# A change to a kernel

A Trainium2 kernel in Tile for eight cores. Each change is traced through the code before it is run; then its result is given, and at the end why.

## The inputs

From the reference program:

~~~python
D_MODEL = 1024
BATCH = 1
SEQ = 2048
DEPTH = 1
DEC_BATCH = 1
DEC_SEQ = 256
PAST_LEN = 128
DA_HEADS = 4
DA_HEAD_DIM = 64
DA_V_DIM = 2 * DA_HEAD_DIM
DA_WIDTH = DA_HEADS * DA_V_DIM
RW_WIDTH = D_MODEL - DA_WIDTH
RW_HEAD = 64
RW_HEADS = RW_WIDTH // RW_HEAD
DECAY_LORA = 64
ICLR_LORA = 64
GATE_LORA = 128
D_FF = 4 * D_MODEL
ROPE_THETA = 10000.0
Q_BLOCK = 128
NORM_EPS = 1e-6
LN_X_EPS = 64e-5
DA_QK_COLS = DA_HEADS * 2 * DA_HEAD_DIM
DA_COLS = 2 * DA_QK_COLS + DA_WIDTH
RW_COLS = 3 * RW_WIDTH + DECAY_LORA + ICLR_LORA + GATE_LORA
IN_COLS = DA_COLS + RW_COLS
kernel_name = "hymba_diffattn_birwkv7_encoder"
_first_inputs = setup_float32
_narrow_inputs = setup_float32
~~~

The reference program's inputs, by name, type and shape, before any split over the cores:

~~~text
x_prompt: bfloat16 [1, 2048, 1024]
x_sample: bfloat16 [1, 256, 1024]
norm1_g: bfloat16 [1, 1024]
w_in: bfloat16 [1, 1024, 3328]
q_norm_g: bfloat16 [1, 64]
k_norm_g: bfloat16 [1, 64]
lam_q1: bfloat16 [1, 64]
lam_k1: bfloat16 [1, 64]
lam_q2: bfloat16 [1, 64]
lam_k2: bfloat16 [1, 64]
subln_g: bfloat16 [1, 128]
mu_prev: bfloat16 [1, 1792]
mu_next: bfloat16 [1, 1792]
w0: bfloat16 [1, 2, 512]
w_up: bfloat16 [1, 2, 64, 512]
a0: bfloat16 [1, 2, 512]
a_up: bfloat16 [1, 2, 64, 512]
g_up: bfloat16 [1, 128, 512]
k_k: bfloat16 [1, 512]
k_a: bfloat16 [1, 512]
r_k: bfloat16 [1, 8, 64]
ln_x_g: bfloat16 [1, 512]
ln_x_b: bfloat16 [1, 512]
w_out: bfloat16 [1, 1024, 1024]
norm2_g: bfloat16 [1, 1024]
w_ff1: bfloat16 [1, 1024, 4096]
w_ff2: bfloat16 [1, 4096, 1024]
~~~

## The kernel

This version passes the check below. Parts that the changes do not touch are left out, as marked.

~~~python
import math
from contextlib import ExitStack
import numpy as np
import concourse.bass as bass
from concourse import mybir
from concourse.kernels.custom_comms.mesh import (
    tile_mesh_allgather_device,
    tile_mesh_alltoall_device,
)
F32 = mybir.dt.float32
BF = mybir.dt.bfloat16
FH = mybir.dt.float16
AF = mybir.ActivationFunctionType
OP = mybir.AluOpType
AX = mybir.AxisListType
GROUPS = [list(range(8))]
SHARD = ("core_a", "core_b", "hbm")
CDEC = math.exp(-0.5)
T = 2304
SEGS = [(0, 512), (512, 512), (1024, 512), (1536, 512), (2048, 256)]
def input_shard_spec():
    return {}
# ... lines 23 to 56 left out
def kernel(tc, ins, outs, dbg=None):
# ... lines 58 to 61 left out
    def dump(name, ap):
        if dbg is not None:
            dbg(nc, name, ap)
# ... lines 65 to 69 left out
    V = nc.vector
    A = nc.scalar
    G = nc.gpsimd
    PE = nc.tensor
    SY = nc.sync
    PEE = mybir.EngineType.PE
    E2 = (slice(0, 64), slice(64, 128))
    base = es.enter_context(tc.tile_pool(name="base", bufs=1))
    psum = es.enter_context(tc.tile_pool(name="psum", bufs=1, space=bass.MemoryType.PSUM))
    def ps(tag, dt=F32, n=512):
        nb = {"s": 3, "pv": 1, "ra": 2, "rb": 2}[tag]
        return psum.tile([128, n], dt, tag=tag, bufs=nb, name="ps_" + tag)
    early = tc.alloc_tile_pool(name="early", bufs=1, side="right")
    am = tc.alloc_tile_pool(name="am", bufs=1)
    mid = tc.alloc_tile_pool(name="mid", bufs=1)
    e0 = tc.alloc_tile_pool(name="e0", bufs=1)
    xp = e0.tile([128, 2, 1024], BF, name="xp")
    xs = e0.tile([38, 1024], BF, name="xs")
# ... lines 88 to 93 left out
    g1b = e0.tile([128, 1024], BF, name="g1b")
# ... lines 95 to 97 left out
    cfh = base.tile([128, 256], FH, name="cfh")
    SY.dma_start(out=cfh[:], in_=cfh_d[:, :])
    for j, (src, off) in enumerate(
        (
            (x_pr, (p128 + 2047) % 2048),
# ... lines 103 to 108 left out
    ):
        SY.dma_start(out=xs[32 + j : 33 + j, :], in_=src[bass.ds(off, 1), :])
    perm = cfh[:, 0:128]
    idh = cfh[:, 128:256]
    colb = base.tile([128, 16], BF, name="colb")
    colb2 = base.tile([128, 4], BF, name="colb2")
    V.memset(colb[:, 0:5], 0.0)
    hmk = base.tile([128, 6], F32, name="hmk")
    with nc.allow_non_contiguous_dma("columns"):
        SY.dma_start(out=hmk[:], in_=hm_d[bass.ds(pid, 1), :].partition_broadcast(128))
        for j, nm in ((1, "mu_prev"), (2, "mu_next")):
            src = ins[nm][0]
            SY.dma_start(out=colb2[:, j - 1 : j + 2 : 2], in_=src[1536:1792].rearrange("(j c) -> c j", j=2))
    w = ins["w_in"][0]
    def wload(name, parts, pool=None):
        n = sum(p[1] for p in parts)
        t_ = (pool or early).tile([128, 8, n], BF, name=name)
        o = 0
        for off, c in parts:
            SY.dma_start(out=t_[:, :, o : o + c], in_=w[:, bass.ds(off, c)].rearrange("(k p) c -> p k c", p=128))
            o += c
        return t_
# ... lines 131 to 135 left out
    with nc.allow_non_contiguous_dma("columns"):
        for j, nm in ((1, "mu_prev"), (2, "mu_next")):
            src = ins[nm][0]
            for h in range(2):
                SY.dma_start(out=colb[E2[h], j : j + 1], in_=src[bass.ds(p64 + 512 * h, 64)].unsqueeze(1))
            SY.dma_start(out=colb[0:64, j + 2 : j + 3], in_=src[bass.ds(p64 + 1024, 64)].unsqueeze(1))
        for d in range(2):
            SY.dma_start(out=colb[E2[d], 9:10], in_=ins["w0"][0][d][bass.ds(p64, 64)].unsqueeze(1))
# ... lines 144 to 149 left out
    colf = base.tile([128, 32], F32, name="colf")
# ... lines 151 to 161 left out
    wup = base.tile([128, 2, 64], BF, name="wup")
    SY.dma_start(out=wup[0:64, :, :], in_=ins["w_up"][0][:, :, bass.ds(p64, 64)].rearrange("d r c -> r d c"))
    SY.dma_start(out=wup[64:128, :, :], in_=ins["a_up"][0][:, :, bass.ds(p64, 64)].rearrange("d r c -> r d c"))
    cbf = base.tile([128, 128 + 128 + 64 + 640 + 512], BF, name="cbf")
# ... lines 166 to 171 left out
    rope = early.tile([128, 2, 2048], FH, name="rope")
    SY.dma_start(out=rope[:], in_=cs_d[:, :, :])
    gup = base.tile([128, 64], BF, name="gup")
    SY.dma_start(out=gup[:], in_=ins["g_up"][0][:, bass.ds(p64, 64)])
    lnb_ = base.tile([128, 2, 64], BF, name="lnb_")
    SY.dma_start(out=lnb_[:, 0, :], in_=ins["ln_x_g"][0][bass.ds(p64, 64)].partition_broadcast(128))
    SY.dma_start(out=lnb_[:, 1, :], in_=ins["ln_x_b"][0][bass.ds(p64, 64)].partition_broadcast(128))
    lamb = base.tile([128, 4, 64], BF, name="lamb")
    for j, nm in enumerate(("lam_q1", "lam_k1", "lam_q2", "lam_k2")):
        SY.dma_start(out=lamb[:, j, :], in_=ins[nm][0].partition_broadcast(128))
    def cf(j, r=slice(0, 128)):
        return colf[r, j : j + 1]
    A.preload_act_table_set("natural_log_exp_and_others")
    def rs_pow(out, in_, epsj, rows=slice(0, 128), tmp=None):
        tmp = out if tmp is None else tmp
        A.activation(out=tmp, in_=in_, func=AF.Ln, bias=cf(epsj, rows))
        A.activation(out=out, in_=tmp, func=AF.Exp, scale=-0.5)
    def sigm(out, in_):
        A.activation(out=in_, in_=in_, func=AF.Ln, bias=1.0)
        A.activation(out=out, in_=in_, func=AF.Exp, scale=-1.0)
    hTA = early.tile([128, 8, 8, 128], FH, name="hTA")
    hTB = early.tile([128, 8, 8, 128], FH, name="hTB")
    hTs = early.tile([128, 8, 256], FH, name="hTs")
    hmA = e0.tile([128, 8, 128], FH, name="hmA")
    hmB = e0.tile([128, 8, 128], FH, name="hmB")
    hmS = e0.tile([128, 8, 32], FH, name="hmS")
    hmC = e0.tile([128, 8, 6], FH, name="hmC")
    hb = e0.tile([128, 3, 1024], FH, name="hb")
    st = e0.tile([128, 8], F32, name="st")
    sqj = e0.tile([128, 1024], F32, name="sqj")
    def norm_tile(ti):
        n = 128 if ti < 2 else 38
        src = xp[:, ti, :] if ti < 2 else xs[:]
        A.activation(out=sqj[:n, :], in_=src, func=AF.Square, scale=1.0 / 32, accum_out=st[:n, ti : ti + 1])
        rs_pow(st[:n, 3 + ti : 4 + ti], st[:n, ti : ti + 1], 21, slice(0, n))
        V.scalar_tensor_tensor(out=hb[:n, ti, :], in0=src, scalar=st[:n, 3 + ti : 4 + ti], in1=g1b[:n, :], op0=OP.mult, op1=OP.mult)
        for q in range(2):
            pt = ps(("ra", "rb")[q], FH, 4 * n)
            for k in range(4):
                PE.transpose(pt[:, k * n : k * n + n], hb[:n, ti, (q * 4 + k) * 128 : (q * 4 + k + 1) * 128], idh[:n, :n])
            ks = slice(q * 4, q * 4 + 4)
            pv = pt[:].rearrange("p (k n) -> p k n", k=4)
            cp = V.tensor_copy if q == 0 else A.copy
            if ti == 0:
                cp(out=hmA[:, ks, :], in_=pv)
            elif ti == 1:
                cp(out=hmB[:, ks, :], in_=pv)
            else:
                cp(out=hmS[:, ks, :], in_=pv[:, :, 0:32])
                cp(out=hmC[:, ks, :], in_=pv[:, :, 32:38])
    norm_tile(0)
    tile_mesh_allgather_device(tc, hTA[:], hmA[:], "R p k f -> S p R k f", replica_groups=GROUPS)
# ... lines 224 to 226 left out
    def mucoef(a, b):
        V.tensor_copy(out=colf[:, 1 + 2 * a : 1 + 2 * b], in_=colb2[:] if a == 2 else colb[:, 1:5])
        V.tensor_tensor(out=colf[:, 16 + a : 16 + b], in0=colf[:, 1 + 2 * a : 1 + 2 * b : 2], in1=colf[:, 2 + 2 * a : 2 + 2 * b : 2], op=OP.add)
        V.tensor_scalar(out=colf[:, 16 + a : 16 + b], in0=colf[:, 16 + a : 16 + b], scalar1=-1.0, scalar2=1.0, op0=OP.mult, op1=OP.add)
    mucoef(2, 4)
    mucoef(0, 2)
    V.tensor_copy(out=colf[:, 0:1], in_=colb[:, 0:1])
    V.tensor_copy(out=colf[:, 9:14], in_=colb[:, 9:14])
    V.tensor_scalar(out=colf[0:64, 0:1], in0=colf[0:64, 0:1], scalar1=0.125, scalar2=None, op0=OP.mult)
    V.tensor_scalar(out=colf[:, 9:11], in0=colf[:, 9:11], scalar1=-1.0, scalar2=None, op0=OP.mult)
    V.tensor_scalar(out=colf[:, 20:21], in0=colf[:, 12:13], scalar1=-1.0, scalar2=1.0, op0=OP.mult, op1=OP.add)
    lg = mid.tile([128, 8, 2, 292], FH, name="lg")
    ml = e0.tile([128, 2, 292], FH, name="ml")
    zl = e0.tile([128, 2, 296], FH, name="zl")
    G.memset(zl[:], 0.0)
    for j in range(2):
        pt = ps("s")
# ... lines 244 to 248 left out
        V.tensor_tensor(out=zl[:, j, 0:261:130], in0=pt[:, 288:291], in1=hmk[:, 0:3], op=OP.mult)
        V.tensor_tensor(out=zl[:, j, 129:260:130], in0=pt[:, 291:293], in1=hmk[:, 3:5], op=OP.mult)
        V.tensor_tensor(out=zl[:, j, 293:294], in0=pt[:, 293:294], in1=hmk[:, 5:6], op=OP.mult)
        m_ = ml[:, j, :]
        jj = 2 + j
        V.tensor_scalar(out=m_, in0=zl[:, j, 1:293], scalar1=cf(16 + jj), scalar2=None, op0=OP.mult)
        V.scalar_tensor_tensor(out=m_, in0=zl[:, j, 0:292], scalar=cf(1 + 2 * jj), in1=m_, op0=OP.mult, op1=OP.add)
        V.scalar_tensor_tensor(out=m_, in0=zl[:, j, 2:294], scalar=cf(2 + 2 * jj), in1=m_, op0=OP.mult, op1=OP.add)
        le = e0.tile([128, 292], F32, tag="le", name="le")
        if j == 0:
            A.activation(out=le[0:64, :], in_=ml[0:64, 0, :], func=AF.Exp, scale=2.0)
            sigm(le[0:64, :], le[0:64, :])
            V.tensor_scalar(out=ml[0:64, 0, :], in0=le[0:64, :], scalar1=-2.0, scalar2=1.0, op0=OP.mult, op1=OP.add)
        else:
            A.activation(out=le[:], in_=m_, func=AF.Exp, scale=-1.0)
# ... lines 264 to 266 left out
    dm = mid.tile([128, 6, 128], FH, name="dm")
# ... lines 268 to 274 left out
    dv = mid.tile([64, 3, 64], FH, name="dv")
    for q in range(3):
        cc_ = (17, 3, 4)[q]
        V.tensor_scalar(out=dv[:, q, :], in0=idh[0:64, 0:64], scalar1=colf[0:64, cc_ : cc_ + 1], scalar2=None, op0=OP.mult)
    Z = {}
    for nm, rows in (("rk", 128), ("v", 64)):
        Z[nm] = mid.tile([rows, 2312], FH, name="z_" + nm)
        for c in (0, 2050, 2308):
            G.memset(Z[nm][:, c : c + 2], 0.0)
    gss = mid.tile([128, 256], FH, name="gss")
    vt = mid.tile([128, 18, 64], BF, name="vt")
    qaug = am.tile([128, T], FH, name="qaug")
    kaug = am.tile([128, T], FH, name="kaug")
# ... lines 288 to 290 left out
    vda = am.tile([128, 18, 130], BF, name="vda")
    G.memset(vda[:, :, 128:129], 1.0)
    y0 = mid.tile([128, 18, 64], BF, name="y0")
    reff = mid.tile([128, T], BF, name="reff")
    pq_ = mid.tile([128, 36, 192], BF, name="pq_")
    V.memset(pq_[:, :, 0:128], 0.0)
    gS = mid.tile([128, 36], F32, name="gS")
    bon = mid.tile([128, 18], F32, name="bon")
    zal = mid.tile([128, 36, 64], BF, name="zal")
    zst = mid.tile([128, 36, 64], BF, name="zst")
    oa = [base.tile([128, 8, 128], BF, name="oa%d" % t) for t in range(2)]
    orw = base.tile([128, 8, 2, 64], BF, name="orw")
    osm = base.tile([32, 8, 192], BF, name="osm")
    osw = base.tile([128, 2, 64], BF, name="osw")
    e0.release()
    pp = tc.alloc_tile_pool(name="pp", bufs=1)
    el = tc.alloc_tile_pool(name="el", bufs=1)
    tr = tc.alloc_tile_pool(name="tr", bufs=1)
    def as_seg(ap, i):
        return ap.rearrange("p (r f) -> p r f", r=4) if i < 4 else ap
    def seg_rhs(i, k):
        if i < 2:
            return hTA[:, 4 * i : 4 * i + 4, k, :]
        if i < 4:
            return hTB[:, 4 * i - 8 : 4 * i - 4, k, :]
        return hTs[:, k, :]
    def seg_l(i, rows):
        if i < 2:
            return lg[rows, 4 * i : 4 * i + 4, 0, 0:128]
        if i < 4:
            return lg[rows, 4 * i - 8 : 4 * i - 4, 0, 130:258]
        return lg[rows, :, 0, 260:292]
    def proj(wt, i, n, m, tag="s"):
        pt = ps(tag)
        for k in range(8):
            PE.matmul(as_seg(pt[:m, :n], i), wt[:, k, :], seg_rhs(i, k), start=(k == 0), stop=(k == 7))
        return pt
    def zoff(i):
        return 2 + SEGS[i][0] + (2 if i == 4 else 0)
    def inproj(i):
        s0, n = SEGS[i]
        for j, (nm, wt, m) in enumerate((("rk", w_rk, 128), ("v", w_vv, 64))):
            pt = proj(wt, i, n, m, ("ra", "rb")[j])
            A.copy(out=Z[nm][:, zoff(i) : zoff(i) + n], in_=pt[:m, :n])
    QB = 1
    def qkproj(i):
        s0, n = SEGS[i]
        pq = proj(w_qk, i, n, 128)
        sq = early.tile([128, 512], BF, tag="qsqk", name="qsqk", bufs=QB)
        A.activation(out=sq[:, :n], in_=pq[:, :n], func=AF.Square, scale=0.125)
        pss = ps("pv")
        PE.matmul(pss[:, :n], bd1, sq[:, :n], start=True, stop=True)
        lnv = early.tile([128, 512], F32, tag="qyr", name="qyr", bufs=QB)
        rs_pow(lnv[:, :n], pss[:, :n], 21)
        xn = early.tile([128, 512], FH, tag="qxn", name="qxn", bufs=QB)
        V.scalar_tensor_tensor(out=xn[:, :n], in0=pq[:, :n], scalar=cf(0), in1=lnv[:, :n], op0=OP.mult, op1=OP.mult)
# ... lines 347 to 349 left out
        t1 = early.tile([128, 512], FH, tag="qkk", name="qkk", bufs=QB)
        V.tensor_tensor(out=t1[:, :n], in0=pr[:, :n], in1=rope[:, 1, r0 : r0 + n], op=OP.mult)
        G.tensor_tensor(out=xn[:, :n], in0=xn[:, :n], in1=rope[:, 0, r0 : r0 + n], op=OP.mult)
        V.tensor_tensor(out=t1[:, :n], in0=t1[:, :n], in1=xn[:, :n], op=OP.add)
        SY.dma_start(out=qaug[0:64, s0 : s0 + n], in_=t1[0:64, :n])
        SY.dma_start(out=kaug[0:64, s0 : s0 + n], in_=t1[64:128, :n])
    def vproj(i):
        b0 = SEGS[i][0] // 128
        nb = SEGS[i][1] // 128
        pt = ps(("ra", "rb")[i % 2])
        for b in range(nb):
            for k in range(8):
# ... lines 362 to 369 left out
    def tt(nm, dt=FH, n=512, bufs=None):
        return el.tile([128, n], dt, tag=nm, name=nm, bufs=bufs)
    def elem(i):
# ... lines 373 to 375 left out
        N = slice(0, n)
# ... lines 377 to 389 left out
        V.tensor_copy(out=r2[:, N], in_=pr_[:, N])
# ... lines 391 to 401 left out
        lc = tt("lc", F32)
        V.tensor_tensor_scan(out=lc[:, N], data0=rst[:, N], data1=sg[:, N], initial=0.0, op0=OP.mult, op1=OP.add)
        lo, hi = (0, 32) if i < 4 else (32, 36)
        A.activation(out=gS[0:64, c0 : c0 + nch], in_=lc[0:64, 63:n:64], func=AF.Exp, scale=-CDEC)
# ... lines 406 to 410 left out
        V.tensor_tensor(out=lc[64:128, N], in0=lc[64:128, N], in1=sg[64:128, N], op=OP.subtract)
# ... lines 412 to 422 left out
        V.tensor_tensor(out=ea[:, N], in0=er[:, N], in1=ew[:, N], op=OP.mult)
        kk = tt("kk")
        V.scalar_tensor_tensor(out=kk[:, N], in0=k2[:, N], scalar=cf(11), in1=lnk[:, N], op0=OP.mult, op1=OP.mult)
        ak = tt("ak")
        V.tensor_scalar(out=ak[:, N], in0=a_[:, N], scalar1=cf(12), scalar2=cf(20), op0=OP.mult, op1=OP.add)
        V.tensor_tensor(out=ak[:, N], in0=ak[:, N], in1=k2[:, N], op=OP.mult)
        V.tensor_tensor(out=a_[:, N], in0=a_[:, N], in1=kk[:, N], op=OP.mult)
        pb = tt("pb", BF)
        G.tensor_tensor(out=pb[:, N], in0=r2[:, N], in1=ak[:, N], op=OP.mult)
        ra = tr.tile([128, 2, n], BF, tag="RA%d" % i, name="RA")
        bt = tr.tile([128, n], BF, tag="Bt%d" % i, name="Bt")
        kt = tr.tile([128, n], BF, tag="Kt%d" % i, name="Kt")
        V.tensor_tensor(out=ra[:, 1, N], in0=kk[:, N], in1=ea[:, N], op=OP.mult)
        V.tensor_tensor(out=bt[:, N], in0=a_[:, N], in1=ek[:, N], op=OP.mult)
        V.tensor_tensor(out=kt[:, N], in0=ak[:, N], in1=ek[:, N], op=OP.mult)
        V.tensor_tensor(out=ra[:, 0, N], in0=r2[:, N], in1=er[:, N], op=OP.mult)
        nb = n // 128
        b0 = s0 // 128
        pv_ = ps("pv")
        for b in range(nb):
            for q in range(3):
# ... lines 444 to 448 left out
        V.tensor_copy(out=bon[:, b0 : b0 + nb], in_=pv_[:, 256 : 256 + nb])
        return ra, bt, kt
    evac_n = [0]
    def evac(out, in_):
        evac_n[0] += 1
        if evac_n[0] % 8 in (1, 4, 6):
            V.tensor_copy(out=out, in_=in_)
        else:
            A.copy(out=out, in_=in_)
    def rwbatch(groups):
        st_ = []
        for ng, i, gi, (ra, bt, kt) in groups:
            st_.append(dict(n=ng % 4, i=i, gi=gi, ra=ra, bt=bt, kt=kt, gb=SEGS[i][0] // 128 + gi * 2))
        def scores(g):
            ra, bt, kt = g["ra"], g["bt"], g["kt"]
            t_ = g["n"]
            g["RH"] = tr.tile([128, 2, 2, 128], BF, tag="RH%d" % t_, name="RH")
            g["TK"] = tr.tile([128, 2, 2, 2, 64], BF, tag="TK%d" % t_, name="TK")
            g["S"] = tr.tile([128, 2, 2, 192], BF, tag="S%d" % t_, name="Sb")
            g["X"] = [tr.tile([128, 2, 192], BF, tag="L%d1%d" % (t_, d), name="Xb") for d in range(2)]
            for d in range(2):
                G.tensor_copy(out=g["X"][d][:, :, 128:192], in_=i64.unsqueeze(1).broadcast_to([128, 2, 64]))
            for bi in range(2):
                lb = g["gi"] * 2 + bi
                tok = slice(lb * 128, lb * 128 + 128)
                for d in range(2):
                    sc = ps(("ra", "rb")[d])
                    dr = E2[d]
                    for e in range(2):
                        ch = slice(lb * 128 + e * 64, lb * 128 + e * 64 + 64)
                        er = E2[e]
                        PE.matmul(sc[er, :].rearrange("p (a b) -> p a b", a=2)[:, :, 0:64], bt[dr, ch], ra[dr, :, ch], start=True, stop=True)
                        PE.matmul(sc[er, 64:192].rearrange("p (a b) -> p a b", a=2), kt[dr, ch], ra[dr, :, ch], start=True, stop=True)
                        PE.matmul(sc[er, 192:256], ra[dr, 1, ch], bt[dr, ch], start=True, stop=True)
                    V.tensor_tensor(out=g["X"][d][:, bi, 0:128], in0=sc[:, 192:320], in1=mask[d][:, 192:320], op=OP.mult)
                    V.tensor_tensor(out=g["S"][:, bi, d, :], in0=sc[:, 0:192], in1=mask[d][:, 0:192], op=OP.mult)
                pt = ps("ra", BF, 1024)
                PE.transpose(pt[:, 0:128], ra[:, 1, tok], idb)
                PE.transpose(pt[:, 128:256], bt[:, tok], idb)
                PE.transpose(pt[:, 256:384], kt[:, tok], idb)
# ... lines 489 to 497 left out
        def makv(g):
            bk = [ps("ra"), ps("rb")]
            for bi in range(2):
                for d in range(2):
                    for e in range(2):
                        er = E2[e]
                        PE.matmul(bk[e][er, (bi * 2 + d) * 64 : (bi * 2 + d) * 64 + 64], g["S"][er, bi, d, 128:192], vt[er, g["gb"] + bi, :], start=True, stop=True)
            for e in range(2):
                er = E2[e]
                evac(g["RH"][er, :, :, 64:128], bk[e][er, 0:256].rearrange("p (b d c) -> p b d c", b=2, d=2))
        def level(g, lv):
            wd = (192, 192, 192, 192, 128, 64)[lv]
            cur = g["cur"]
            bk = [ps("ra"), ps("rb")]
            nx = [tr.tile([128, 2, 192], BF, tag="L%d%d%d" % (g["n"], lv % 2, p), name="Lv") for p in range(2)]
            with tc.manual_schedule(engines={PEE}):
                for bi in range(2):
                    for u in range(2):
                        for p in range(2):
                            d, e = (u, p) if lv % 2 == 0 else (p, u)
                            X, XT, TT_, XTT = cur[bi, d, e]
# ... lines 519 to 541 left out
        def tx(g):
            bk = [ps("ra"), ps("rb")]
            for bi in range(2):
                for d in range(2):
                    for e in range(2):
                        er = E2[e]
                        PE.matmul(bk[e][er, (bi * 2 + d) * 128 : (bi * 2 + d) * 128 + 128], g["cur"][bi, d, e], g["RH"][er, bi, d, :], start=True, stop=True)
            g["WU"] = tr.tile([128, 2, 2, 128], BF, tag="WU%d" % g["n"], name="WU")
            for e in range(2):
                er = E2[e]
                evac(g["WU"][er, :, :, :], bk[e][er, 0:512].rearrange("p (b d c) -> p b d c", b=2, d=2))
        def pqy(g):
            bk = [ps("ra"), ps("rb")]
            S, wu, TK, gb, i, gi, ra = g["S"], g["WU"], g["TK"], g["gb"], g["i"], g["gi"], g["ra"]
            with tc.manual_schedule(engines={PEE}):
                for bi in range(2):
# ... lines 558 to 578 left out
            for e in range(2):
                for d in range(2):
# ... lines 581 to 587 left out
                    evac(dst, bk[e][dr, 128:384].rearrange("p (q s c) -> p s q c", q=2, s=2))
                rr = ra[:, 0, gi * 256 : gi * 256 + 256].rearrange("p (b f) -> p b f", b=2)[:, :, e * 64 : e * 64 + 64]
                ro = reff[:, gb * 128 : gb * 128 + 256].rearrange("p (b f) -> p b f", b=2)[:, :, e * 64 : e * 64 + 64]
                V.tensor_tensor(out=ro, in0=bk[e][:, 0:128].rearrange("p (b f) -> p b f", b=2), in1=rr, op=OP.add)
                er = E2[e]
                evac(y0[er, gb : gb + 2, :], bk[e][er, 384:512].rearrange("p (b c) -> p b c", b=2))
# ... lines 594 to 597 left out
    def chain(lo, hi, a, b):
        if a == lo:
            G.memset(zst[:, lo, :], 0.0)
        for s in range(a, b):
            pz = ps("ra")
            with tc.manual_schedule(engines={PEE}):
                PE.matmul(pz[:, 0:64], idb, pq_[:, s, 128:192], start=True, stop=False)
                PE.matmul(pz[:, 0:64], pq_[:, s, 0:128], zst[:, s, :], start=False, stop=True)
            V.tensor_scalar(out=zst[:, s + 1, :], in0=pz[:, 0:64], scalar1=gS[:, s : s + 1], scalar2=None, op0=OP.mult)
    def align(lo, hi, a, b):
        V.tensor_copy(out=zal[0:64, a:b, :], in_=zst[0:64, a:b, :])
        r0 = lo + hi - 1 - a
        r1 = lo + hi - 1 - b
        rev = slice(r0, None if r1 < 0 else r1, -1)
        A.copy(out=zal[64:128, a:b, :], in_=zst[64:128, rev, :])
    def post(b0, nb, pp):
        pz = ps("rb")
        pg = ps("ra")
        for b in range(nb):
            for e in range(2):
# ... lines 618 to 623 left out
                lh = lg[:, b0 + b - 8, 1, 130:258]
            else:
                lh = gss[:, b * 128 : b * 128 + 128]
            PE.matmul(pg[:, b * 64 : b * 64 + 64], lh, gup[:], start=True, stop=True)
        bs = slice(b0, b0 + nb)
        N = slice(0, nb)
        def t3(nm, dt):
            return pp.tile([128, 4, 64], dt, tag=nm, name=nm)
        def bc(ap):
            return ap.unsqueeze(2).broadcast_to([128, nb, 64])
        def bc2(ap):
            return ap.unsqueeze(1).broadcast_to([128, nb, 64])
        y = t3("py", F32)
        V.tensor_tensor(out=y[:, N, :], in0=pz[:, : nb * 64].rearrange("p (b c) -> p b c", c=64), in1=y0[:, bs, :], op=OP.add)
        s_ = pp.tile([128, 32], F32, tag="pst", name="pst")
        V.tensor_reduce(out=s_[:, 0:nb], in_=y[:, N, :], axis=AX.X, op=OP.add)
        V.tensor_scalar(out=s_[:, 0:nb], in0=s_[:, 0:nb], scalar1=1.0 / 64, scalar2=None, op0=OP.mult)
        V.tensor_tensor(out=y[:, N, :], in0=y[:, N, :], in1=bc(s_[:, 0:nb]), op=OP.subtract)
        y2 = t3("py2", F32)
        A.activation(out=y2[:, N, :], in_=y[:, N, :], func=AF.Square, scale=0.125)
        V.tensor_reduce(out=s_[:, 8 : 8 + nb], in_=y2[:, N, :], axis=AX.X, op=OP.add)
        rs_pow(s_[:, 16 : 16 + nb], s_[:, 8 : 8 + nb], 23)
        V.tensor_tensor(out=y2[:, N, :], in0=y[:, N, :], in1=bc(s_[:, 16 : 16 + nb]), op=OP.mult)
        V.tensor_tensor(out=y2[:, N, :], in0=y2[:, N, :], in1=bc2(lnb_[:, 0, :]), op=OP.mult)
        vb = t3("pvb", F32)
        G.tensor_tensor(out=vb[:, N, :], in0=vt[:, bs, :], in1=bc(bon[:, bs]), op=OP.mult)
        G.tensor_tensor(out=vb[:, N, :], in0=vb[:, N, :], in1=bc2(lnb_[:, 1, :]), op=OP.add)
        V.tensor_tensor(out=y2[:, N, :], in0=y2[:, N, :], in1=vb[:, N, :], op=OP.add)
        oo = orw[:, b0 % 8 : b0 % 8 + nb, b0 // 8, :] if b0 < 16 else osw[:]
        V.tensor_tensor(out=oo, in0=pg[:, : nb * 64].rearrange("p (b c) -> p b c", c=64), in1=y2[:, N, :], op=OP.mult)
        if b0 == 16:
            for b in range(2):
                for s4 in range(4):
                    SY.dma_start(out=osm[:, b * 4 + s4, 128:192], in_=osw[s4 * 32 : s4 * 32 + 32, b, :])
    tl = {}
    def hp(f, *args):
        with tc.high_priority():
            return f(*args)
    inproj(0)
    inproj(1)
    qkproj(0)
    vproj(0)
    qkproj(1)
    vproj(1)
    inproj(2)
    inproj(3)
    tl[0] = hp(elem, 0)
    qkproj(2)
    vproj(2)
    tl[3] = hp(elem, 3)
    qkproj(3)
    vproj(3)
    inproj(4)
    G.tensor_copy(out=gss[:].rearrange("p (r f) -> p r f", r=8), in_=lg[:, :, 1, 260:292])
    qkproj(4)
    vproj(4)
    for i in (4, 1, 2):
        tl[i] = hp(elem, i)
    early.release()
    wo_p = tc.alloc_tile_pool(name="wo_p", bufs=1, side="right")
    w_o = wo_p.tile([128, 8, 1024], BF, name="w_o")
    SY.dma_start(out=w_o[:], in_=ins["w_out"][0].rearrange("(k p) c -> p k c", p=128))
    rp = [wo_p.tile([128, 8, 128], BF, name="rp%d" % t) for t in range(2)]
    rrw = wo_p.tile([128, 8, 2, 64], BF, name="rrw")
    rsm = wo_p.tile([32, 8, 192], BF, name="rsm")
    attp = tc.alloc_tile_pool(name="attp", bufs=1, side="right")
    def attn(q0, nq, k0, nk, kb0):
        nqb = nq // 128
        nkc = (nk + 511) // 512
        kc = min(nk, 512)
        nkt = nk // 128
        st = {}
        def p1(qb, c):
            if not st:
                st["mx"] = attp.tile([128, 4, 4], F32, tag="mx", name="mx", bufs=2)
            pt = ps("s")
            PE.matmul(pt[:, :kc], qaug[:, q0 + qb * 128 : q0 + qb * 128 + 128], kaug[:, k0 + c * 512 : k0 + c * 512 + kc], start=True, stop=True)
            V.tensor_reduce(out=st["mx"][:, qb, c : c + 1], in_=pt[:, :kc], axis=AX.X, op=OP.max)
        def p1e():
            nmh = attp.tile([128, 4], FH, tag="nmh", name="nmh", bufs=2)
            V.tensor_reduce(out=nmh[:, :nqb], in_=st["mx"][:, :nqb, :nkc], axis=AX.X, op=OP.max, negate=True)
            pm = ps("pv")
            for qb in range(nqb):
                PE.matmul(pm[64:65, qb * 128 : qb * 128 + 128], nmh[:, qb : qb + 1], idh, start=True, stop=True)
            A.copy(out=qaug[64:65, q0 : q0 + nq], in_=pm[64:65, :nq])
        def p2(k):
            if k == 0:
                st["P"] = attp.tile([128, 16, 512], BF, tag="P", name="P", bufs=2)
            pt = ps("s")
            PE.matmul(pt[:, :nq], kaug[:, k0 + k * 128 : k0 + k * 128 + 128], qaug[:, q0 : q0 + nq], start=True, stop=True)
            A.activation(out=st["P"][:, k, :nq], in_=pt[:, :nq], func=AF.Exp)
        ql = 128 if nk > 256 else 32
        def pv(qi):
            po = ps("pv")
            for k in range(nkt):
                PE.matmul(po[:ql, 0:129], st["P"][:, k, qi * ql : qi * ql + ql], vda[:, kb0 + k, 0:129], start=(k == 0), stop=(k == nkt - 1))
            rc = attp.tile([128, 1], F32, tag="rc", name="rc", bufs=4)
            V.reciprocal(out=rc[:ql, :], in_=po[:ql, 128:129])
            qb = q0 // 128 + qi
            oo = oa[qb // 8][:, qb % 8, :] if nk > 256 else osm[:, qi, 0:128]
            A.activation(out=oo, in_=po[:ql, 0:128], func=AF.Copy, scale=rc[:ql, :])
        return (
            [lambda qb=qb, c=c: p1(qb, c) for qb in range(nqb) for c in range(nkc)],
            p1e,
            [lambda k=k: p2(k) for k in range(nkt)],
            [lambda qi=qi: pv(qi) for qi in range(nq // ql)],
        )
    sa = attn(2048, 256, 2048, 256, 16)
    ga = [attn(g * 512, 512, 0, 2048, 0) for g in range(4)]
    def att_prog():
        for f in sa[0] + [sa[1]] + sa[2] + sa[3]:
            f()
        yield
        for j, f in enumerate(ga[0][0]):
            f()
            if j % 2 == 1:
                yield
        ga[0][1]()
        for g in range(4):
            for j in range(16):
                ga[g][2][j]()
                if g < 3:
                    ga[g + 1][0][j]()
                if g > 0 and j in (1, 3, 5, 7):
                    ga[g - 1][3][j // 2]()
                if j == 15 and g < 3:
                    ga[g + 1][1]()
                if j == 8 and g == 2:
                    tile_mesh_alltoall_device(tc, rp[0][:], oa[0][:], "R p S c -> S p R c", replica_groups=GROUPS)
                yield
        for f in ga[3][3]:
            f()
    ap_ = att_prog()
    def att(n):
        for _ in range(n):
            next(ap_, None)
    order = [(0, 0), (3, 1), (0, 1), (3, 0), (4, 0), (1, 0), (2, 1), (1, 1), (2, 0)]
    start = [0, 1, 3, 5, 10, 11, 13, 15, 20]
    after = {
        1: [(chain, 0, 32, 0, 4)],
        3: [(chain, 0, 32, 4, 8)],
        4: [(chain, 32, 36, 32, 35), (align, 32, 36, 32, 36), (post, 16, 2, pp)],
        6: [(chain, 0, 32, 8, 12)],
        8: [(chain, 0, 32, 12, 24), (align, 0, 32, 8, 24), (post, 4, 4, pp), (post, 8, 4, pp), (chain, 0, 32, 24, 31), (align, 0, 32, 0, 8), (align, 0, 32, 24, 32)],
    }
    progs = {}
    for step in range(30):
        for gidx, (i, gi) in enumerate(order):
            k = step - start[gidx]
            if k < 0 or k >= 10:
                continue
            if k == 0:
                progs[gidx] = rwbatch([(gidx, i, gi, tl[i])])[0]
            hp(progs[gidx][k])
            if k == 9:
                for a_ in after.get(gidx, ()):
                    hp(*a_)
        if step >= 2:
            att(3)
    with tc.high_priority():
        post(0, 4, pp)
        post(12, 4, pp)
    tr.release()
    el.release()
    pp.release()
    mid.release()
    tile_mesh_alltoall_device(tc, rsm[:], osm[:], "R p S c -> S p R c", replica_groups=GROUPS)
    tile_mesh_alltoall_device(tc, rrw[:], orw[:], "R p S t c -> S p R t c", replica_groups=GROUPS)
    att(100)
    tile_mesh_alltoall_device(tc, rp[1][:], oa[1][:], "R p S c -> S p R c", replica_groups=GROUPS)
    wf = tc.alloc_tile_pool(name="wf", bufs=1)
    x1 = wf.tile([128, 3, 1024], F32, name="x1")
    h2T = wf.tile([128, 8, 288], FH, name="h2T")
    u2 = wf.tile([128, 32, 288], BF, name="u2")
    xr = wf.tile([128, 3, 1024], BF, name="xr")
    g2b = wf.tile([128, 1024], BF, name="g2b")
    sub = wf.tile([128, 128], BF, name="sub")
    sm = wf.tile([128, 64], F32, name="sm")
    SY.dma_start(out=sub[:], in_=ins["subln_g"][0].partition_broadcast(128))
    SY.dma_start(out=xr[:, 0, :], in_=x_pr[bass.ds(p128, 128), :])
    SY.dma_start(out=xr[:, 1, :], in_=x_pr[bass.ds(p128 + 1024, 128), :])
    SY.dma_start(out=xr[0:32, 2, :], in_=x_sm[bass.ds(p32, 32), :])
    SY.dma_start(out=g2b[:], in_=ins["norm2_g"][0].partition_broadcast(128))
    G.tensor_scalar(out=sub[:], in0=sub[:], scalar1=0.8, scalar2=None, op0=OP.mult)
    lamt = wf.tile([128, 2, 64], F32, name="lamt")
    V.tensor_tensor(out=lamt[:, 0, :], in0=lamb[:, 0, :], in1=lamb[:, 1, :], op=OP.mult)
    V.tensor_tensor(out=lamt[:, 1, :], in0=lamb[:, 2, :], in1=lamb[:, 3, :], op=OP.mult)
    lams = wf.tile([128, 4], F32, name="lams")
    V.tensor_reduce(out=lams[:, 0:2], in_=lamt[:], axis=AX.X, op=OP.add)
    A.activation(out=lams[:, 0:2], in_=lams[:, 0:2], func=AF.Exp)
    V.tensor_tensor(out=lams[:, 2:3], in0=lams[:, 1:2], in1=lams[:, 0:1], op=OP.subtract)
    V.tensor_scalar(out=lams[:, 2:3], in0=lams[:, 2:3], scalar1=0.2, scalar2=None, op0=OP.subtract)
    neglam = lams[:, 2:3]
    wf1 = tc.alloc_tile_pool(name="wf1", bufs=1)
    wch = []
    def wdma(o, i_):
        d = SY.dma_start(out=o, in_=i_)
        if len(wch) >= 2:
            tc.add_manual_dep(d.ins, wch[-2].ins.name, mybir.DependencyInfo(mybir.DependencyClass.Sync, mybir.DependencyReason.DATA), reason="weight stream")
        wch.append(d)
    w1 = []
    for c in range(4):
        w1.append(wf1.tile([128, 8, 1024], BF, name="w1_%d" % c))
        for q in range(2):
            wdma(w1[c][:, :, q * 512 : q * 512 + 512], ins["w_ff1"][0][:, c * 1024 + q * 512 : c * 1024 + q * 512 + 512].rearrange("(k p) c -> p k c", p=128))
    TC = {0: 0, 2: 128, 1: 160}
    def front(ti):
        n = 128 if ti < 2 else 32
        tcs = slice(TC[ti], TC[ti] + n)
        def src(r):
            return rp[ti][:, r, :] if ti < 2 else rsm[:, r, 0:128]
        od = wf.tile([128, 4, 128], F32, tag="od", name="od")
        mx_ = wf.tile([128, 1024], BF, tag="mxd", name="mxd")
        for h in range(4):
            V.scalar_tensor_tensor(out=od[:n, h, :], in0=src(2 * h + 1), scalar=neglam[:n], in1=src(2 * h), op0=OP.mult, op1=OP.add)
        o_ = ti * 16
        for h in range(4):
            A.activation(out=mx_[:n, h * 128 : h * 128 + 128], in_=od[:n, h, :], func=AF.Square, scale=128**-0.5, accum_out=sm[:n, o_ + h : o_ + h + 1])
        rs_pow(sm[:n, o_ + 4 : o_ + 8], sm[:n, o_ : o_ + 4], 21, slice(0, n))
        for h in range(4):
            V.scalar_tensor_tensor(out=mx_[:n, h * 128 : h * 128 + 128], in0=od[:n, h, :], scalar=sm[:n, o_ + 4 + h : o_ + 5 + h], in1=sub[:n, :], op0=OP.mult, op1=OP.mult)
        rwsrc = rrw[:, :, ti, :] if ti < 2 else rsm[:, :, 128:192]
        G.tensor_copy(out=mx_[:n, 512:1024].rearrange("p (r c) -> p r c", r=8), in_=rwsrc)
        mt = wf.tile([128, 8, 128], BF, tag="mt", name="mt")
        for q in range(2):
            pt = ps("rb", BF, 1024)
            for k in range(4):
                PE.transpose(pt[:, k * n : k * n + n], mx_[:n, (q * 4 + k) * 128 : (q * 4 + k + 1) * 128], idb[:n, :n])
            evac(mt[:, q * 4 : q * 4 + 4, 0:n], pt[:, : 4 * n].rearrange("p (k n) -> p k n", k=4))
        for hf in range(2):
            po = ps("ra")
            for k in range(8):
                PE.matmul(po[:n, :], mt[:, k, 0:n], w_o[:, k, hf * 512 : hf * 512 + 512], start=(k == 0), stop=(k == 7))
            V.tensor_tensor(out=x1[:n, ti, hf * 512 : hf * 512 + 512], in0=po[:n, :], in1=xr[:n, ti, hf * 512 : hf * 512 + 512], op=OP.add)
        h2 = wf.tile([128, 1024], FH, tag="mxd", name="h2")
        A.activation(out=h2[:n, :], in_=x1[:n, ti, :], func=AF.Square, scale=1.0 / 32, accum_out=sm[:n, o_ + 12 : o_ + 13])
        rs_pow(sm[:n, o_ + 13 : o_ + 14], sm[:n, o_ + 12 : o_ + 13], 21, slice(0, n))
        V.scalar_tensor_tensor(out=h2[:n, :], in0=x1[:n, ti, :], scalar=sm[:n, o_ + 13 : o_ + 14], in1=g2b[:n, :], op0=OP.mult, op1=OP.mult)
        for q in range(2):
            pt = ps("rb", FH, 1024)
            for k in range(4):
                PE.transpose(pt[:, k * n : k * n + n], h2[:n, (q * 4 + k) * 128 : (q * 4 + k + 1) * 128], idh[:n, :n])
            evac(h2T[:, q * 4 : q * 4 + 4, tcs], pt[:, : 4 * n].rearrange("p (k n) -> p k n", k=4))
    def ff1(c0, n, nm):
        m = 0
        while m < 32:
            mm = min(nm, 32 - m)
            pu = ps("ra")
            for j in range(mm):
                mj = m + j
                for k in range(8):
                    PE.matmul(pu[:, j * n : j * n + n], w1[mj // 8][:, k, (mj % 8) * 128 : (mj % 8) * 128 + 128], h2T[:, k, c0 : c0 + n], start=(k == 0), stop=(k == 7))
            pv = pu[:, 0 : mm * n].rearrange("p (j n) -> p j n", j=mm)
            ur = wf.tile([128, 512], FH, tag="ur", name="ur")
            uv = ur[:, 0 : mm * n].rearrange("p (j n) -> p j n", j=mm)
            A.activation(out=uv, in_=pv, func=AF.Relu)
            V.tensor_tensor(out=u2[:, m : m + mm, c0 : c0 + n], in0=uv, in1=uv, op=OP.mult)
            m += mm
    front(2)
    front(0)
    ff1(0, 160, 3)
    attp.release()
    w2 = []
    w2src = ins["w_ff2"][0].rearrange("(k p) c -> p k c", p=128)
    def w2load(pool, c):
        t_ = pool.tile([128, 32, 256], BF, name="w2_%d" % c)
        for q in range(2):
            wdma(t_[:, q * 16 : q * 16 + 16, :], w2src[:, q * 16 : q * 16 + 16, c * 256 : (c + 1) * 256])
        w2.append(t_)
    w2p = tc.alloc_tile_pool(name="w2p", bufs=1, side="right")
    w2load(w2p, 0)
    w2load(w2p, 1)
    front(1)
    ff1(160, 128, 4)
    dump("x1", x1[:, 0:2, :])
    wf1.release()
    wf2 = tc.alloc_tile_pool(name="wf2", bufs=1)
    w2load(wf2, 2)
    w2load(wf2, 3)
    ogp = tc.alloc_tile_pool(name="ogp", bufs=1, side="right")
    ob = xr
    for pc in range(4):
        for mh in range(2):
            m = 2 * pc + mh
            pu = ps("s")
            for k in range(32):
                PE.matmul(pu[:, 0:288], w2[pc][:, k, mh * 128 : mh * 128 + 128], u2[:, k, :], start=(k == 0), stop=(k == 31))
            ft = ogp.tile([128, 288], BF, tag="ft", name="ft", bufs=2)
            A.copy(out=ft[:], in_=pu[:, 0:288])
            pt = ps("ra", BF, 1024)
            for ti in range(3):
                n = 128 if ti < 2 else 32
                PE.transpose(pt[:n, ti * 128 : ti * 128 + 128], ft[:, TC[ti] : TC[ti] + n], idb)
            ms = slice(m * 128, m * 128 + 128)
            V.tensor_tensor(out=ob[:, 0:2, ms], in0=pt[:, 0:256].rearrange("p (t c) -> p t c", t=2), in1=x1[:, 0:2, ms], op=OP.add)
            V.tensor_tensor(out=ob[0:32, 2, ms], in0=pt[0:32, 256:384], in1=x1[0:32, 2, ms], op=OP.add)
        pcs = slice(pc * 256, pc * 256 + 256)
        og = ogp.tile([128, 8, 2, 256], BF, tag="og", name="og", bufs=1)
        ogs = ogp.tile([32, 8, 256], BF, tag="ogs", name="ogs", bufs=1)
        tile_mesh_allgather_device(tc, ogs[:], ob[0:32, 2, pcs], "R p f -> S p R f", replica_groups=GROUPS)
        tile_mesh_allgather_device(tc, og[:], ob[:, 0:2, pcs], "R p t f -> S p R t f", replica_groups=GROUPS)
        SY.dma_start(out=outs[1][0][:, pcs].rearrange("(r p) d -> p r d", p=32), in_=ogs[:])
        for t in range(2):
            SY.dma_start(out=outs[0][0][t * 1024 : t * 1024 + 1024, pcs].rearrange("(r p) d -> p r d", p=128), in_=og[:, :, t, :])
    ogp.release()
    w2p.release()
    wo_p.release()
    wf2.release()
    wf.release()
    am.release()
    es.close()
~~~

## The check

Each version is built for the chip and then run in the instruction-level simulator with its race detector on. The run must end, and the outputs must be finite and agree with the reference within bounds. A version can fail by a data race, a semaphore race, a deadlock, NaN or inf, wrong values, a read of memory that it has not written, or a refusal by the build. The simulator fills memory that was never written with NaN and refuses most reads of bytes that still belong to an earlier tile. Tile gives a tile its slot at its first write; tiles of one tag take their slots in the order in which the code first writes them, while other ready work may be reordered; a deadlock over slots is found when the kernel is built.

## Change 1, to the kernel above

~~~diff
--- before.py
+++ after.py
@@ -821,21 +821,23 @@
         if len(wch) >= 2:
             tc.add_manual_dep(d.ins, wch[-2].ins.name, mybir.DependencyInfo(mybir.DependencyClass.Sync, mybir.DependencyReason.DATA), reason="weight stream")
         wch.append(d)
+    attp.release()
+    wr = tc.alloc_tile_pool(name="wr", bufs=1, side="right")
     w1 = []
     for c in range(4):
-        w1.append(wf1.tile([128, 8, 1024], BF, name="w1_%d" % c))
+        w1.append((wf1 if c < 3 else wr).tile([128, 8, 1024], BF, name="w1_%d" % c))
         for q in range(2):
             wdma(w1[c][:, :, q * 512 : q * 512 + 512], ins["w_ff1"][0][:, c * 1024 + q * 512 : c * 1024 + q * 512 + 512].rearrange("(k p) c -> p k c", p=128))
     TC = {0: 0, 2: 128, 1: 160}
-    def front(ti):
+    def front(ti, tp, tw):
         n = 128 if ti < 2 else 32
         tcs = slice(TC[ti], TC[ti] + n)
         def src(r):
             return rp[ti][:, r, :] if ti < 2 else rsm[:, r, 0:128]
-        od = wf.tile([128, 4, 128], F32, tag="od", name="od")
-        mx_ = wf.tile([128, 1024], BF, tag="mxd", name="mxd")
-        for h in range(4):
-            V.scalar_tensor_tensor(out=od[:n, h, :], in0=src(2 * h + 1), scalar=neglam[:n], in1=src(2 * h), op0=OP.mult, op1=OP.add)
+        od = wf.tile([128, 4, 128], F32, tag="od%d" % ti, name="od")
+        mx_ = wf.tile([128, 1024], BF, tag="mxd%d" % ti, name="mxd")
+        sv = rp[ti][:] if ti < 2 else rsm[:, :, 0:128]
+        V.scalar_tensor_tensor(out=od[:n], in0=sv[:, 1:8:2, :], scalar=neglam[:n], in1=sv[:, 0:8:2, :], op0=OP.mult, op1=OP.add)
         o_ = ti * 16
         for h in range(4):
             A.activation(out=mx_[:n, h * 128 : h * 128 + 128], in_=od[:n, h, :], func=AF.Square, scale=128**-0.5, accum_out=sm[:n, o_ + h : o_ + h + 1])
@@ -844,23 +846,23 @@
             V.scalar_tensor_tensor(out=mx_[:n, h * 128 : h * 128 + 128], in0=od[:n, h, :], scalar=sm[:n, o_ + 4 + h : o_ + 5 + h], in1=sub[:n, :], op0=OP.mult, op1=OP.mult)
         rwsrc = rrw[:, :, ti, :] if ti < 2 else rsm[:, :, 128:192]
         G.tensor_copy(out=mx_[:n, 512:1024].rearrange("p (r c) -> p r c", r=8), in_=rwsrc)
-        mt = wf.tile([128, 8, 128], BF, tag="mt", name="mt")
+        mt = wf.tile([128, 8, 128], BF, tag="mt%d" % ti, name="mt")
         for q in range(2):
-            pt = ps("rb", BF, 1024)
+            pt = ps(tp, BF, 1024)
             for k in range(4):
                 PE.transpose(pt[:, k * n : k * n + n], mx_[:n, (q * 4 + k) * 128 : (q * 4 + k + 1) * 128], idb[:n, :n])
             evac(mt[:, q * 4 : q * 4 + 4, 0:n], pt[:, : 4 * n].rearrange("p (k n) -> p k n", k=4))
         for hf in range(2):
-            po = ps("ra")
+            po = ps(tw)
             for k in range(8):
                 PE.matmul(po[:n, :], mt[:, k, 0:n], w_o[:, k, hf * 512 : hf * 512 + 512], start=(k == 0), stop=(k == 7))
             V.tensor_tensor(out=x1[:n, ti, hf * 512 : hf * 512 + 512], in0=po[:n, :], in1=xr[:n, ti, hf * 512 : hf * 512 + 512], op=OP.add)
-        h2 = wf.tile([128, 1024], FH, tag="mxd", name="h2")
+        h2 = wf.tile([128, 1024], FH, tag="mxd%d" % ti, name="h2")
         A.activation(out=h2[:n, :], in_=x1[:n, ti, :], func=AF.Square, scale=1.0 / 32, accum_out=sm[:n, o_ + 12 : o_ + 13])
         rs_pow(sm[:n, o_ + 13 : o_ + 14], sm[:n, o_ + 12 : o_ + 13], 21, slice(0, n))
         V.scalar_tensor_tensor(out=h2[:n, :], in0=x1[:n, ti, :], scalar=sm[:n, o_ + 13 : o_ + 14], in1=g2b[:n, :], op0=OP.mult, op1=OP.mult)
         for q in range(2):
-            pt = ps("rb", FH, 1024)
+            pt = ps(tp, FH, 1024)
             for k in range(4):
                 PE.transpose(pt[:, k * n : k * n + n], h2[:n, (q * 4 + k) * 128 : (q * 4 + k + 1) * 128], idh[:n, :n])
             evac(h2T[:, q * 4 : q * 4 + 4, tcs], pt[:, : 4 * n].rearrange("p (k n) -> p k n", k=4))
@@ -879,10 +881,9 @@
             A.activation(out=uv, in_=pv, func=AF.Relu)
             V.tensor_tensor(out=u2[:, m : m + mm, c0 : c0 + n], in0=uv, in1=uv, op=OP.mult)
             m += mm
-    front(2)
-    front(0)
+    front(0, "rb", "ra")
+    front(2, "rb", "ra")
     ff1(0, 160, 3)
-    attp.release()
     w2 = []
     w2src = ins["w_ff2"][0].rearrange("(k p) c -> p k c", p=128)
     def w2load(pool, c):
@@ -890,14 +891,13 @@
         for q in range(2):
             wdma(t_[:, q * 16 : q * 16 + 16, :], w2src[:, q * 16 : q * 16 + 16, c * 256 : (c + 1) * 256])
         w2.append(t_)
-    w2p = tc.alloc_tile_pool(name="w2p", bufs=1, side="right")
-    w2load(w2p, 0)
-    w2load(w2p, 1)
-    front(1)
+    w2load(wr, 0)
+    front(1, "pv", "s")
     ff1(160, 128, 4)
     dump("x1", x1[:, 0:2, :])
     wf1.release()
     wf2 = tc.alloc_tile_pool(name="wf2", bufs=1)
+    w2load(wf2, 1)
     w2load(wf2, 2)
     w2load(wf2, 3)
     ogp = tc.alloc_tile_pool(name="ogp", bufs=1, side="right")
@@ -926,7 +926,7 @@
         for t in range(2):
             SY.dma_start(out=outs[0][0][t * 1024 : t * 1024 + 1024, pcs].rearrange("(r p) d -> p r d", p=128), in_=og[:, :, t, :])
     ogp.release()
-    w2p.release()
+    wr.release()
     wo_p.release()
     wf2.release()
     wf.release()
~~~

### Trace

1. The hunks, in order.
 - `attp.release()` moves up to just after `wdma`. A right-side pool `wr` opens there. `w1[3]` goes to `wr`; `w1[0..2]` stay in `wf1`.
 - `front(ti, tp, tw)` takes PSUM tags. `od`, `mxd`, `mt` get per-`ti` tags, with bufs 1 in `wf`. Four `scalar_tensor_tensor` calls become one over `sv[:, 1:8:2, :]` and `sv[:, 0:8:2, :]`.
 - The transposes of `mx_` and `h2` use `tp`, and the `w_o` matmuls use `tw`. `h2` takes tag `mxd%d`.
 - Call order becomes `front(0, "rb", "ra")`, `front(2, "rb", "ra")`, `ff1(0, 160, 3)`. The later `attp.release()` is removed.
 - `w2p` disappears. `w2load(wr, 0)` stays early, and `front(1, "pv", "s")` follows. `w2load(wf2, 1)` joins slices 2 and 3 in `wf2`.
 - At the end `wr.release()` replaces `w2p.release()`.

2. Early `attp.release()`. Does anything use `attp` afterwards? Its tiles `mx`, `nmh`, `P`, `rc` are made only within `attn` closures. The generator is exhausted before `wf` opens, by `att(100)` at the latest. `wr` is right-side, above `wo_p`, where `attp` was. The DMA into `w1[3]` overlaps old `P` bytes, and Tile's release tracking makes it wait for the last `pv` matmuls. Those depend on nothing in `wr`, so no cycle arises.

3. Stack order. On the right: `wo_p`, `wr`, `ogp`, closed by `ogp.release()`, `wr.release()`, `wo_p.release()`. On the left: base, am, wf, wf1; `wf1.release()` is followed by `wf2`. The last-in-first-out order is kept on both sides.

4. Are the tiles in `wr` two slots or one? Names are `w1_3` and `w2_0`, so two tags. The unchanged `wf2` likewise holds `w2_2` and `w2_3` through one Python variable `t_`, both live. Thus `wr` is 2 × 16384 = 32768 bytes per partition, held to the end although `w1[3]` is last read in `ff1(160, 128, 4)`.

5. The merged vector instruction. For `ti` 0, `sv = rp[0][:]` is [128, 8, 128]; the slice `1:8:2` gives heads 1, 3, 5, 7 and `0:8:2` gives 0, 2, 4, 6. Both are [128, 4, 128], equal to `od[:128]`. For `ti` 2, `rsm[:, :, 0:128]` has 32 partitions and `od[:32]` matches, as does `neglam[:32]`. Every operand starts at partition 0 in SBUF. Values equal those of the loop: `src(2h+1)*neglam + src(2h)`.

6. PSUM. `ps("pv", BF, 1024)` and `ps("pv", FH, 1024)` are 2048 bytes, one bank, and `ps("s")` is one bank of F32. The tags total 3+1+2+2 = 8 banks, unchanged. In `front(1)` each of the four `pv` tiles is transposed, evacuated and then replaced, so the single slot cannot circle. The attention users of `pv` and `s` precede in code, and the final loop's `ps("s")` follows.

7. Order of `front` calls and tags. `h2` in `mxd0` is first written after the transposes of `mx_` in `mxd0`, which is a forward dependency. `sm` columns are `ti*16` onward: 0–13, 32–45, 16–29, disjoint. `h2T` columns 0–127, 128–159 and 160–287 are written before `ff1` reads 0–159 and 160–287.

8. Weight stream. `wch` issues w1 (8 DMAs), w2_0 (2), then w2_1, w2_2, w2_3 (6), each depending on the DMA two back. `w2_0` lands in its own slot in `wr`. `w2_1` must wait for `wf1` readers, which need only earlier DMAs. The list order gives `w2[pc]` correctly for pc 0 to 3. No deadlock here.

9. Space while `wf1` is open. base, printed tiles padded to 32: cfh 512, colb 32, colb2 32, hmk 32, colf 128, wup 256, cbf 2944, gup 128, lnb_ 256, lamb 512, oa 4096, orw 2048, osm 3072, osw 256 = 14304. am: 4608 + 4608 + 4704 = 13920. wf: x1 12288, h2T 4608, u2 18432, xr 6144, g2b 2048, sub 256, sm 256, lamt 512, lams 32, ur 1024 = 45600; with od, mxd, mt at three tags of 2048 each, +18432 = 64032. wf1: 49152. wo_p: 16384 + 4096 + 2048 + 3072 = 25600. wr: 32768. The sum is 14304 + 13920 + 64032 + 49152 + 25600 + 32768 = 199776. This fits.

10. Space in the last loop. `wf2` now holds three slices, 49152, the same as `wf1` did. `ogp` is opened on top: ft 576 × 2 = 1152, og 8·2·256·2 = 8192, ogs 8·256·2 = 4096, together 13440. The total is 199776 + 13440 = 213216 bytes per partition. The Trainium skill's SBUF page puts the usable part at 224 − 16 = 208 KiB, which is 212992. The total is 224 bytes over.

11. Could the count be too high? Every tile listed is printed with its shape; lines left out can only add tiles to base or am, never remove them. Without any padding, colb2 is 8, hmk 24, vda 4680 and lams 16, a saving of 24 + 8 + 24 + 16 = 72 bytes, leaving 213144, still 152 over. Neither `am` nor `wo_p` is released before the loop.

12. Cross-check on the earlier version: `wf` 51744, `wf2` 32768, `w2p` 32768, giving 28224 + 51744 + 32768 + 25600 + 32768 + 13440 = 184544, which fits. The growth is 12288 from the split tags plus 16384 from the dead `w1_3` slot kept alive in `wr`, 28672 in all, and 184544 + 28672 = 213216 agrees with step 10.

13. Is the limit exactly 208 KiB? The skill writes it as approximate, so a small excess is not absolute proof; but the excess is a lower bound, and omitted tiles may raise it. The limit is not far above, since the carveout is stated as 16 KiB.

14. Weighing. Dataflow, tags, PSUM and pool order all close. The fault met first is at the opening of `ogp`, where left and right stacks would overlap by at least about 150 bytes. The forecast is that the build refuses for lack of SBUF space; the remaining chance is that the builder's limit is slightly larger.

Verdict before the run: the build refuses it (chance of passing: 17 in 100).

### Result

The version was refused by the build.

~~~text
ValueError: Not enough space for pool "ogp" with 13.125 kb per partition, max_allocated=0 in MemoryType.SB. There was 12.75 kb per partition left
Pool allocated at kernel.py:903
~~~

## Trying a fix

Step 10 found this fault. The message's 13.125 kb is its 13440 bytes for `ogp`; 12.75 kb is 13056, so 384 are missing, not 224. Reusing the `w1_3` slot that step 12 calls dead for `w2_1` frees 16384 bytes and keeps every split tag and early load.

~~~diff
--- before.py
+++ after.py
@@ -826,5 +826,5 @@
     w1 = []
     for c in range(4):
-        w1.append((wf1 if c < 3 else wr).tile([128, 8, 1024], BF, name="w1_%d" % c))
+        w1.append((wf1 if c < 3 else wr).tile([128, 8, 1024], BF, tag="w1_%d" % c, name="w1_%d" % c))
         for q in range(2):
             wdma(w1[c][:, :, q * 512 : q * 512 + 512], ins["w_ff1"][0][:, c * 1024 + q * 512 : c * 1024 + q * 512 + 512].rearrange("(k p) c -> p k c", p=128))
@@ -888,5 +888,5 @@
     w2src = ins["w_ff2"][0].rearrange("(k p) c -> p k c", p=128)
     def w2load(pool, c):
-        t_ = pool.tile([128, 32, 256], BF, name="w2_%d" % c)
+        t_ = pool.tile([128, 32, 256], BF, tag="w1_3" if c == 1 else "w2_%d" % c, name="w2_%d" % c)
         for q in range(2):
             wdma(t_[:, q * 16 : q * 16 + 16, :], w2src[:, q * 16 : q * 16 + 16, c * 256 : (c + 1) * 256])
@@ -898,5 +898,5 @@
     wf1.release()
     wf2 = tc.alloc_tile_pool(name="wf2", bufs=1)
-    w2load(wf2, 1)
+    w2load(wr, 1)
     w2load(wf2, 2)
     w2load(wf2, 3)
~~~

`wf2` falls to 32768 bytes and `wr` stays at 32768, so `ogp` finds 13056 + 16384 = 29440 bytes for its 13440. Both tiles of tag `w1_3` are 16384 bytes. `w2_1` now waits for the last matmuls of `ff1(160, 128, 4)` on `w1[3]`, which need only earlier weight DMAs, so the manual dependencies close no cycle. The remaining risk is a fault of change 1 that the refused allocation hid. Chance of passing: 87 in 100.

The patched version passed the check.

The build took the patched version and the check passed, so `ogp` fits; the patched version was not run on a chip. The patch cures the shortage. It gives up an overlap: `w2_1` would have lain over `w1` slices read before `w1[3]`, and now waits for the last reader of `w1[3]`. Fewer slots for the `od`, `mxd` and `mt` tags could also free room. "need only earlier weight DMAs" is false: those matmuls also read `h2T` from `front(1)`. The conclusion stands, because `front(1)` reads no `w2` slice.

## Why change 1 failed

The deciding rule is the build's own: a pool must fit in what the pools open at that moment leave, and a slot whose tile has been read for the last time counts until its pool is released, though a later tile of its tag can take it over without adding to the count. Before the change these lines were protected by one slot per tag for `od`, `mxd` and `mt`, and by all four `w1` slices lying in `wf1`, which was released before `wf2` and `ogp` were opened.

On a chip. The build refuses this version, so no program exists and nothing reaches a chip.

The trace in hindsight. The forecast was right, for the real cause. Steps 9, 10 and 12 decided it. One figure differs from the message: step 10's excess of 224 bytes. The printed tiles do recount to its 213216, so the other 160 bytes come from something not printed or from the builder's accounting; which is not settled. Step 11 had allowed for more from left-out lines, and its floor of 152 holds. The doubt in steps 13 and 14, whether the builder's limit is large enough to take the pool, is settled: the pool did not fit. The message does not give the limit itself. Step 8's "which need only earlier DMAs" is false as the try's sentence is: the readers of `wf1` also need `h2T`, which `front` computes, and its finding of no deadlock is unaffected. The trace named no second fault, and the passing run of the patched version showed none.

To carry over. When a change splits a tag into several or moves a weight slice into a pool that stays open longer, add up in bytes, at each later opening of a pool, that pool and every pool still open, dead slots included, and compare that with the usable partition.
